# A change to a kernel

A Trainium2 kernel in raw Bass. Each change is traced through the code before it is run; then its result is given, and at the end why.

## The inputs

From the reference program:

~~~python
D_MODEL = 1024
BATCH = 1
SEQ = 512
DEPTH = 1
HEAD_DIM = 64
NSA_HEADS = 8
NSA_KV = 2
SWA_HEADS = 8
SWA_KV = 1
CMP_STRIDE = 16
CMP_LEN = 2 * CMP_STRIDE
CMP_HIDDEN = 256
SEL_LEN = 64
SEL_TOPN = 16
SEL_LOCAL = 2
NSA_WINDOW = 512
SWA_WINDOW = 128
Q_BLOCK = 128
D_FF = 2816
ROPE_THETA = 10000.0
RMS_EPS = 1e-6
FFN_HALF = 0.5
NEG_INF = -1e30
FORCE = 1e9
NSA_Q_W = NSA_HEADS * HEAD_DIM
NSA_KV_W = NSA_KV * HEAD_DIM
NSA_GATE_W = 3 * NSA_HEADS
SWA_Q_W = SWA_HEADS * HEAD_DIM
SWA_KV_W = SWA_KV * HEAD_DIM
IN_WIDTHS = (NSA_Q_W, NSA_KV_W, NSA_KV_W, NSA_KV_W, NSA_KV_W, NSA_KV_W, NSA_KV_W, NSA_GATE_W,
             SWA_Q_W, SWA_KV_W, SWA_KV_W, D_MODEL, D_MODEL)
DEPTH_2 = 2
DN_HEADS = 4
DN_DK = 128
DN_DV = 128
DN_QK = DN_HEADS * DN_DK
DN_V = DN_HEADS * DN_DV
DN_CONV = 5
CHUNK = 64
N_DIR = 2
CF_WIDTH = 512
CF_CONV = 31
N_BRANCH = 2
EPS = 1e-6
D_IN = sum(SIZES)
_drawn_inputs = setup_inputs
def setup_inputs(seed=0):
    out = dict(first_inputs(seed))
    for name, value in second_inputs(seed + 1).items():
        if name != "x":
            out[name + "_2"] = value
    return out
def setup_inputs(seed=0):
    import zlib
    import numpy as np
    out = dict(_drawn_inputs(seed))
    spreads = {}
    factors = {'norm_ffn1': 5.194,
     'norm_mix': 8.0,
     'cmp_pe_k': 8.0,
     'cmp_pe_v': 11.509,
     'swa_sinks': 41.733,
     'norm_ffn2': 6.222,
     'cf_conv_b_2': 5.419,
     'cf_ln_w_2': 3.728,
     'cf_ln_b_2': 8.0,
     'gate_b_2': 8.0,
     'dn_norm_w_2': 3.007}
    for name, (base, spread) in spreads.items():
        noise = np.random.default_rng([zlib.crc32(name.encode()), seed]).standard_normal(out[name].shape)
        drawn = base * np.exp(spread * noise) if base else spread * noise
        out[name] = jnp.asarray(drawn.astype(out[name].dtype))
    for name, factor in factors.items():
        out[name] = (out[name] * factor).astype(out[name].dtype)
    return out
~~~

## The kernel

This version passes the check below. Parts that the changes do not touch are left out, as marked.

~~~python
from collections import namedtuple
import numpy as np
import concourse.bass as bass
from concourse import mybir
F32 = mybir.dt.float32
F32R = mybir.dt.float32r
I32 = mybir.dt.int32
U8 = mybir.dt.uint8
ALU = mybir.AluOpType
ACT = mybir.ActivationFunctionType
AX = mybir.AxisListType
P = 128
S = 512
NT = S // P
# ... lines 15 to 21 left out
SCALE = HD ** -0.5
CMP_N = 31
DN_H = 4
# ... lines 25 to 58 left out
BASE = 32
LEVELS = [BASE, 32, 64]
PLACES = {
# ... lines 62 to 132 left out
    "roots": (199296, [P, S], F32),
    "dl": (199296, [P, 2, 6, S], F32),
    "prod": (223872, [P, 2, S], F32),
# ... lines 136 to 144 left out
    "z_cu": (215680, [P, 4, S], F32),
    "fh": (141952, [P, 8, S], F32R),
    "fl": (199296, [P, 8, S], F32R),
}
Memory = namedtuple("Memory", [*PLACES, "ps"])
SIGNALS = (
    "wlo nl_even nl_odd unit xl xh whi eps len_sum len_root spread in_par total sums norm_row rn g_scaled "
# ... lines 152 to 161 stand in the diff
def col(m, name, i=0, n=1):
    return m.cols[:, COLS[name][0] + i:COLS[name][0] + i + n]
def lcl(m, l, name, i=0, n=1):
    return m.lcols[:, l, LCOLS[name][0] + i:LCOLS[name][0] + i + n]
def mat(m, name):
    return m.mats[:, MATS.index(name), :]
def heads4(row):
    return row.unsqueeze(2).broadcast_to([P, DN_H, P])
def all_heads(t):
    return t.unsqueeze(1).broadcast_to([P, DN_H, P])
# ... lines 172 to 174 left out
def delta_buffers(m, d):
    at, st = (per_head(m.rt[:, 2 * d + r, :]) for r in range(2))
# ... lines 177 to 233 left out
Z_BANKS = (6, 7, 4)
# ... lines 235 to 258 left out
def tap_plan():
    done, plan = [0, 0, 0], []
    for c, n in enumerate((1, 2, 4, 2)):
# ... lines 262 to 276 left out
def tensor_engine(pe, m, s):
    ps = m.ps
    ident = mat(m, "ident")
    lands = 0
    def multiply(u, t, out, hi, lo, first, last):
        wh, wl = m.whi[:, u % RING, t * P:(t + 1) * P], m.wlo[:, u % RING, t * P:(t + 1) * P]
# ... lines 283 to 295 stand in the diff
            if token_norm is not None and k == 5:
                norm_rows(token_norm)
        ins.then_inc(s.unit)
    def first_units(u, outs, e, hi=m.xh, lo=m.xl):
        if e == 0:
            very_first_units(u, outs)
            return
        pe.wait_ge(s.wlo, u + 2)
        for k in range(KD):
            pe.wait_ge(s.xl, 8 * X_EVENT[e] + k + 1)
            for n in range(2):
                ins = multiply(u + n, k, outs[n], hi[:, k, :], lo[:, k, :], k == 0, k == KD - 1)
                if k == KD - 1:
                    ins.then_inc(s.unit)
    def very_first_units(u, outs):
        for k in range(KD):
            pe.wait_ge(s.xh, k + 1)
            for n in range(2):
                if k == 0:
                    pe.wait_ge(s.whi, u + n + 1)
                pe.matmul(outs[n], m.whi[:, (u + n) % RING, k * P:(k + 1) * P], m.xh[:, k, :], start=k == 0, stop=False)
        pe.wait_ge(s.wlo, u + 2)
        for k in range(KD):
            for n in range(2):
                pe.matmul(outs[n], m.wlo[:, (u + n) % RING, k * P:(k + 1) * P], m.xh[:, k, :], start=False, stop=False)
        for k in range(KD):
            pe.wait_ge(s.xl, k + 1)
            for n in range(2):
                ins = pe.matmul(outs[n], m.whi[:, (u + n) % RING, k * P:(k + 1) * P], m.xl[:, k, :], start=False,
# ... lines 325 to 327 left out
    def warm_up():
        pe.wait_ge(s.eps, 1)
        for n in range(WARM):
            pe.matmul(ps[:, 7, 0:P], m.ups[:, 0, 0:P], m.ups[:, 0, 0:P], start=True, stop=True)
    def sum_rows(out, rows):
        for n, row in enumerate(rows):
            ins = pe.matmul(out, mat(m, "ones"), row, start=n == 0, stop=n == len(rows) - 1)
        return ins
    def four_sums(out, rows):
        for r in range(4):
            ins = pe.matmul(out[32 * r:32 * r + 32], mat(m, "ones")[:, 0:32], rows[:, r, :], start=True, stop=True)
        ins.then_inc(s.len_sum)
    def spread(count, where):
        pe.wait_ge(s.len_root, count)
# ... lines 342 to 347 stand in the diff
            pe.wait_ge(s.in_par, 32)
        pe.wait_ge(s.total, TOTALS[e])
        sum_rows(ps[:, 6, :], [m.rt[:, 3, :]]).then_inc(s.sums)
    def token_sums(e):
        rows = [m.rt[:, 3, :]] if e == 3 else [m.rt[:, 3, :], square_row(m, 6, KD - 1)]
        pe.wait_ge(s.total, TOTALS[e] - (len(rows) - 1))
        for r, row in enumerate(rows):
# ... lines 355 to 357 left out
            for j in range(NT):
                out = ps[:, 6, j:j + 1] if e == 3 else ps[:, j, 0:1]
                ins = pe.matmul(out, row[:, j * P:(j + 1) * P], mat(m, "ones")[:, 0:1], start=r == 0, stop=r == len(rows) - 1)
        ins.then_inc(s.sums)
    def norm_rows(e):
        pe.wait_ge(s.rms, e + 1)
        for bank in (6,) if e == 3 else (6, 5):
            for j in range(NT):
                ins = pe.matmul(ps[:, bank, j * P:(j + 1) * P], token_norms(m)[:, j:j + 1].broadcast_to([P, P]), ident,
# ... lines 367 to 410 left out
    def rotate(u):
# ... lines 412 to 416 left out
        if u in ROPE_AT:
            pe.wait_ge(s.xr, ROPE_AT[u] + 1)
            pe.matmul(out, mat(m, "rot"), m.xr[:, u % 2, :], start=True, stop=True).then_inc(s.rot)
# ... lines 420 to 424 left out
    def mixer_projections():
# ... lines 426 to 445 left out
        for u in range(2, 16):
# ... lines 447 to 467 left out
            if u == 9:
                pe.wait_ge(s.kc_raw, 1)
                pe.matmul(ps[:, 6, 64:126], mat(m, "rot"), m.hid2[:, 0, 0:62], start=True, stop=True).then_inc(s.kc_rot)
# ... lines 471 to 620 left out
    def layer(l):
# ... lines 622 to 632 left out
        for k in range(KD):
# ... lines 634 to 638 left out
            pe.matmul(out, m.wabh[:, k, :], m.xh[:, k, :], start=k == 0, stop=False)
            pe.matmul(out, m.wabl[:, k, :], m.xh[:, k, :], start=False, stop=False)
            ins = pe.matmul(out, m.wabh[:, k, :], m.xl[:, k, :], start=False, stop=k == KD - 1)
        ins.then_inc(s.ab)
        def keys_by_keys(out, t):
            ts = slice(t * P, (t + 1) * P)
            for n in range(DN_H):
                ins = pe.matmul(out[:, n * P:(n + 1) * P], m.qkv[:, 4 + n, ts], m.qkv[:, 4 + n, ts], start=True,
                                stop=True)
            return ins
        for j in range(12):
# ... lines 650 to 653 left out
            x_unit(u0 + L_QKV + j, ps[:, j % 4, :])
            if j == 0:
                pe.wait_ge(s.ab_raw, l + 1)
                for t in range(NT):
                    ins = pe.transpose(ps[:, 4, 16 * t:16 * t + 16], m.acc[0:16, 2, t * P:(t + 1) * P], ident[0:16, 0:16])
                ins.then_inc(s.ab_t)
            if j == 5:
                pe.wait_ge(s.sq_qkv, 8 * l + 4)
                four_sums(ps[:, 6, :], m.rt)
# ... lines 663 to 669 stand in the diff
                g = m.small[:, 8]
                pe.matmul(ps[:, 4, 0:16], mat(m, "tri_f"), g[:, :, 0:4], start=True, stop=True)
                pe.matmul(ps[:, 4, 16:32], mat(m, "tri_b"), g[:, :, 4:8], start=True, stop=True)
                pe.matmul(ps[:, 4, 32:64], mat(m, "ones"), g, start=True, stop=True).then_inc(s.cum)
                for t in range(3):
                    ins = keys_by_keys(ps[:, 5 + t, :], t)
                ins.then_inc(s.d_kk)
            if j == 10:
# ... lines 678 to 680 left out
                for d in range(2):
                    pe.matmul(ps[:, 6 + d, :], mat(m, "quad"),
                              m.pick[:, 16 * d:16 * d + 16, :].rearrange("p b c -> p (b c)"), start=True, stop=True)
                pe.matmul(ps[:, 4, :], mat(m, "quad"), m.pick_b[:].rearrange("p b c -> p (b c)"), start=True,
                          stop=True).then_inc(s.d_pre)
        for n in range(LEAD_UNITS):
# ... lines 687 to 689 left out
                pe.wait_ge(s.l2, 8 * l + 8)
                first_products(l, 0)
            gate_tiles(l, n, 0, KD)
            if n == 0:
                pe.wait_ge(s.sq_qkv, 8 * l + 8)
                pe.wait_ge(s.qconv, 12 * l + 9)
# ... lines 696 to 724 stand in the diff
            pe.wait_ge(s.wlo, u + 1)
            if n >= 2:
                pe.wait_ge(s.filled, 24 * l + n - 1)
        for t in range(t0, t1):
            ins = multiply(u, t, ps[:, 6 + n % 2, :], m.xh[:, t, :], m.xl[:, t, :], t == 0, t == KD - 1)
        if t1 == KD:
# ... lines 731 to 739 left out
    def first_products(l, i):
        for d, at, X, b, ts, t in chunk(l, i):
            tri = mat(m, "tri_f" if d == 0 else "tri_b")
            g = m.small[:, 8, t, 4 * d:4 * d + 4]
            if i:
                pe.wait_ge(s.d_snew, at - 1)
                pe.wait_ge(s.d_vns, at - 1)
            heads(lambda n, hs: pe.matmul(X[0][:, hs], g[:, n:n + 1].broadcast_to([P, P]), tri, start=True,
# ... lines 748 to 764 left out
    def delta(l):
# ... lines 766 to 769 left out
        for i in range(NT):
# ... lines 771 to 775 left out
            for d, at, X, b, ts, t in both:
                if i:
                    pe.wait_ge(s.d_onew, at - 1)
                pe.wait_ge(s.d_t, level_event(nl, at, 1))
                heads(lambda n, hs: pe.transpose(X[2][:, hs], b.T[:, n, :], ident)).then_inc(s.d_u)
            if i:
                fill(i, "decay")
            for lv in range(1, nl):
                for d, at, X, b, ts, t in both:
                    if lv > 1:
                        pe.wait_ge(s.d_att, at + 1)
                        pe.wait_ge(s.d_t, level_event(nl, at, lv))
                        heads(lambda n, hs: pe.transpose(X[1][:, hs], b.T[:, n, :], ident)).then_inc(s.d_u)
                        pe.wait_ge(s.d_ys, level_event(nl - 1, at, lv - 1))
                    else:
                        pe.wait_ge(s.d_qd, at + 1)
                        pe.wait_ge(s.d_at, at + 1)
                    if lv == 1:
                        half_products(X[0], b.AT, b.T).then_inc(s.d_y)
                    if lv == 1:
                        heads(lambda n, hs: pe.matmul(X[1][:, hs], m.qkv[:, 4 + n, ts], m.qkv[:, n, ts], start=True,
                                                      stop=True)).then_inc(s.d_qk)
                if lv > 1:
                    quarter_products([(X[0], b.AT, b.T, d, 1 - d) for d, at, X, b, ts, t in both]).then_inc(s.d_y, 2)
                fill(i, f"level{lv}")
                for d, at, X, b, ts, t in both:
                    pe.wait_ge(s.d_us, level_event(nl, at, lv))
                    pe.wait_ge(s.d_ys, level_event(nl - 1, at, lv))
# ... lines 804 to 808 left out
            for d, at, X, b, ts, t in both:
                heads(lambda n, hs: pe.transpose(X[0][:, hs], m.qkv[:, 4 + n, ts], ident)).then_inc(s.d_ttk)
            for d, at, X, b, ts, t in both:
                pe.wait_ge(s.d_t, level_event(nl, at, nl))
                heads(lambda n, hs: pe.transpose(X[1][:, hs], b.T[:, n, :], ident)).then_inc(s.d_u)
                heads(lambda n, hs: pe.transpose(X[2][:, hs], m.qkv[:, 8 + n, ts], ident)).then_inc(s.d_ttv)
# ... lines 815 to 828 left out
            for d, at, X, b, ts, t in both:
                pe.wait_ge(s.d_vns, at + 1)
# ... lines 831 to 853 left out
def scalar_engine(act, m, s):
    ps = m.ps
    eps = m.epsc[:, 0:1]
# ... lines 857 to 862 left out
    def then(ins):
        act.wait_ge(s.act_step, step(ins))
    def weights_upto(u):
        nonlocal split
        while split < min(u, N_UNITS):
            slot = split % RING
            act.wait_ge((s.raw0, s.raw1, s.raw2, s.raw3)[slot], 16 * (split // RING + 1))
            act.copy(m.whi[:, slot, :], m.raw[:, slot, :]).then_inc(s.whi)
            split += 1
    def x_high(e, k):
        hi = m.xh if e < 3 else m.fh
# ... lines 874 to 878 left out
        if e < 6:
            act.activation(hi[:, k, :], m.h[:, k, :], ACT.Copy, scale=x_gain(m, e)(k)).then_inc(s.xh)
    def square(e, k):
# ... lines 882 to 888 left out
        scale = m.wfin[:, k:k + 1] if e == 3 else 1.0
# ... lines 890 to 895 left out
        act.activation(out, of, ACT.Sqrt, bias=m.epsc[:, 9:10] if e == 3 else eps, scale=1.0 / D).then_inc(s.root)
# ... lines 897 to 990 left out
    def attention(call):
# ... lines 992 to 995 left out
        def exponents(n):
# ... lines 997 to 1004 left out
            for hh in range(2):
                ins = act.activation(m.pr[:, p, hh * S:hh * S + w], ps[:, 2 * p + hh, 0:w], ACT.Exp,
                                     bias=nm[:, hh:hh + 1], scale=SCALE, accum_out=sm[:, hh:hh + 1])
# ... lines 1008 to 1010 left out
        def evacuate(n):
# ... lines 1012 to 1018 left out
            act.copy(m.pt[:, n % 2, 0, 0:w], ps[:, 5, 0:w]).then_inc(s.pt0)
        def gates(slot):
            for n, t0, t1 in GATE_SLOTS[call][slot]:
                if t0 == 0:
                    weights_upto(u0 + n + AHEAD + 1)
                if t1 == KD:
# ... lines 1025 to 1029 left out
                    act.copy(m.gates[:, 4 * call + n, :], ps[:, 4, :]).then_inc(s.gate_row)
        def compressed_turn(pair):
            act.wait_ge(s.cturn, 2 * call + pair + 1)
            for hh in range(2):
                act.copy(m.ptc[0:31, hh, :], ps[0:31, 5 + hh, :]).then_inc(s.ptc)
        if nsa:
            act.wait_ge(s.csub, call + 1)
            e = m.ce[:].rearrange("p c h i n -> p (c h i) n")[:, :, 0:CMP_N]
            act.activation(e, e, ACT.Exp, scale=SCALE).then_inc(s.cexp)
# ... lines 1039 to 1043 left out
        for n in range(turns):
# ... lines 1045 to 1049 left out
            if call == 3 and n == turns // 2:
                act.wait_ge(s.o_new, 2)
                for k in range(2):
                    act.copy(m.mx_h[:, k, :], m.qall[:, k, :]).then_inc(s.mix_hi)
            if n in (turns // 2 - 1, turns - 1) and not (call == 3 and n == turns - 1):
                act.wait_ge(s.pv, first + n + 1)
                act.copy(m.qall[:, 2 * call + pair, :], ps[:, 7, :]).then_inc(s.o_new)
# ... lines 1057 to 1059 left out
    def merge(g):
        mixer = g == 0
        u0 = U0_MIX + 32 if mixer else U0_LAYER[g - 1] + L_OUT
        if mixer:
            act.wait_ge(s.o_new, 7)
            act.wait_ge(s.unit, u0)
            for k in range(2, KD):
                if k == 5:
                    act.copy(m.gates[:, 15, :], ps[:, 4, :]).then_inc(s.gate_row)
                    act.wait_ge(s.pv, A_FIRST[4])
                    act.copy(m.qall[:, 7, :], ps[:, 7, :]).then_inc(s.o_new)
                if k == 7:
                    act.wait_ge(s.o_new, 8)
                act.copy(m.xh[:, k, :], m.qall[:, k, :]).then_inc(s.mix_hi)
        y = m.m1_y if mixer else m.m2_y
        for c in range(KD):
            p = c % 2
            weights_upto(u0 + c + AHEAD + 1)
            if mixer:
                if c >= 2:
                    act.wait_ge(s.ysum, c - 1)
                act.wait_ge(s.gate_scaled, 2 * c + 2)
                for r in range(2):
                    act.activation(m.m1_sg[:, p, r, :], m.gates[:, 2 * c + r, :], ACT.Sigmoid).then_inc(s.sg)
# ... lines 1084 to 1086 left out
            act.copy(y[:, 2 * c, :], m.rt[:, p, :]).then_inc(s.yh)
# ... lines 1088 to 1101 left out
    def shared_tap(l, k):
        src, w = m.up[:, 3, k:k + S], lcl(m, l, "cf_w", CF_TAPS * 3 + k)
        if k == 0:
            act.activation(m.cu[:, 3, :], src, ACT.Identity, bias=lcl(m, l, "cf_b", 3), scale=w).then_inc(s.prod)
        else:
            if k >= 3:
                act.wait_ge(s.shared, 30 * l + k - 2)
            act.activation(m.prod[:, k % 2, :], src, ACT.Copy, scale=w).then_inc(s.prod)
    def gate_unit(l, n):
        u = gate_unit_at(l, n)
        act.wait_ge(s.unit, u + 1)
        bias = lcl(m, l, "gate_b", 8 * (n % 2) + n // 2)
        act.activation(m.sg[:, n, :], ps[:, 6 + n % 2, :], ACT.Sigmoid, bias=bias).then_inc(s.filled)
    def layer(l):
# ... lines 1116 to 1121 left out
        for c in range(4):
            weights_upto(u0 + 2 * c + AHEAD + 1)
            act.wait_ge(s.g_scaled, 2 * NF + 4 * l + c + 1)
            act.activation(m.acc[:, c % 2, :], m.acc[:, c % 2, :], ACT.Sigmoid).then_inc(s.glu_sig)
            weights_upto(u0 + 2 * c + AHEAD + 3)
            for k in range(4 * c, 4 * c + 4) if c < 2 else ():
                act.wait_ge(s.y, 8 * l + k + 1)
                act.copy(m.xh[:, k, :], m.rt[:, k % 4, :]).then_inc(s.nh)
# ... lines 1130 to 1132 left out
        act.copy(m.acc[0:16, 2, :], ps[0:16, 4, :]).then_inc(s.ab_raw)
        act.wait_ge(s.up, 4 * l + 4)
        act.wait_ge(s.zero, l + 1)
        def qkv_silu(j):
            act.wait_ge(s.qconv, 12 * l + j + 1)
            act.activation(m.qkv[:, QKV_ORDER[j], :], m.acc[:, j % 2, :], ACT.Silu).then_inc(s.qkv)
            if j < 8:
                act.wait_ge(s.qkv, 12 * l + j + 1)
                sq = m.rt[:, j, :] if j < 4 else m.sqq[:, j - 4, :]
                act.activation(sq, m.qkv[:, QKV_ORDER[j], :], ACT.Square).then_inc(s.sq_qkv)
        def inverse_lengths(count, bank, scale):
            act.wait_ge(s.len_sum, count)
            then(act.activation(ps[:, bank, :], ps[:, bank, :], ACT.Ln, bias=eps, scale=scale))
            act.activation(m.roots[:], ps[:, bank, :], ACT.Exp, scale=-0.5).then_inc(s.len_root)
        def diagonal_blocks(t, bank):
            for q in range(P // BASE):
                rows = slice(q * BASE, (q + 1) * BASE)
                ins = act.copy(m.kk[rows, 4 * t:4 * t + 4, :], per_head(ps[rows, bank, :])[:, :, rows])
            return ins
# ... lines 1152 to 1158 stand in the diff
                act.wait_ge(s.ab_t, l + 1)
                ab = ps[:, 4, 0:16 * NT].rearrange("p (t n) -> p t n", t=NT)
                act.activation(m.small[:, 9], ab[:, :, 8:16], ACT.Sigmoid)
                act.activation(m.small[:, 7, 0, :], lcl(m, l, "a_log", 0, 8), ACT.Exp).then_inc(s.decay)
            if j == 3:
                act.wait_ge(s.soft_dve, 2 * l + 1)
                act.activation(m.small[:, 2], m.small[:, 1], ACT.Exp, scale=-1.0).then_inc(s.soft_act)
            if j == 5:
                act.wait_ge(s.soft_dve, 2 * l + 2)
                act.activation(m.small[:, 5], m.small[:, 3], ACT.Ln).then_inc(s.soft_act)
            if j < POOL_TAPS_QKV:
                shared_tap(l, j)
            if j == 9:
                act.wait_ge(s.cum, l + 1)
                cum = m.dsm[:, 0].rearrange("p t (d n) -> p d t n", d=2)
                act.copy(cum, ps[:, 4, 0:32].rearrange("p (d t n) -> p d t n", d=2, t=NT))
                act.copy(m.dsm[:, 1], ps[:, 4, 32:64].rearrange("p (t n) -> p t n", t=NT)).then_inc(s.cum_s)
# ... lines 1176 to 1179 left out
            if j == 11:
                act.wait_ge(s.d_min, l + 1)
                act.activation(m.blk_l[:], m.blk_l[:], ACT.Exp).then_inc(s.d_dec)
                act.wait_ge(s.d_kk, 8 * l + 2 * l + 2)
                diagonal_blocks(3, 5).then_inc(s.kk_read)
        qkv_silu(11)
# ... lines 1186 to 1192 stand in the diff
                act.wait_ge(s.cum_d, 2 * l + 1)
                act.activation(m.dsm[:, 4], m.dsm[:, 4], ACT.Exp).then_inc(s.cum_s)
            if n == FIRST_PRODUCTS:
                decays(l, 0)
            gate_unit(l, n)
        delta(l)
        def z_unit(n):
            u = u0 + L_Z + n
            weights_upto(u + AHEAD + 1)
            act.wait_ge(s.unit, u + 1)
            z = m.z_o if n < 4 else m.z_cu
            act.activation(z[:, n % 4, :] if n < 7 else ps[:, Z_BANKS[1], :], ps[:, Z_BANKS[n % 3], :], ACT.Silu).then_inc(s.filled)
        def split_rows(k):
            src = m.o[:, k, :] if k < 4 else m.cu[:, k - 4, :]
            act.wait_ge(s.z_used, 8 * l + k + 1)
            act.copy(m.fh[:, k, :], src).then_inc(s.mix_hi)
        weights_upto(u0 + L_Z + AHEAD + 1)
        act.wait_ge(s.d_onew, 8 * l + 8)
        act.wait_ge(s.d_snew, 8 * l + 8)
        for c in range(4):
# ... lines 1213 to 1222 stand in the diff
        z_unit(4)
        z_unit(5)
# ... lines 1225 to 1233 stand in the diff
            act.activation(m.cu[:, c, :], m.cu[:, c, :], ACT.Silu, bias=lcl(m, l, "ln_b", c),
                           scale=lcl(m, l, "ln_w", c)).then_inc(s.cu_silu)
        for k in range(4, 7):
            split_rows(k)
        weights_upto(u0 + L_OUT + AHEAD)
        z_unit(7)
        act.wait_ge(s.z_used, 8 * l + 8)
        act.copy(m.fh[:, 7, :], ps[:, Z_BANKS[1], :]).then_inc(s.mix_hi)
        weights_upto(u0 + L_OUT + AHEAD + 1)
    def decays(l, i):
        if i == 0:
            act.wait_ge(s.cum_d, 2 * l + 2)
        for d, at, X, b, t in chunk(l, i):
# ... lines 1247 to 1250 left out
            for n in range(DN_H):
                ins = act.activation(b.DT[:, n, :], X[0][:, n, :], ACT.Relu, bias=cum[:, n:n + 1], scale=-1.0)
            then(ins)
            act.activation(b.DT, b.DT, ACT.Exp, scale=-1.0).then_inc(s.d_dec)
            act.activation(b.qd, X[0], ACT.Exp).then_inc(s.d_qd)
# ... lines 1256 to 1258 left out
    def delta(l):
# ... lines 1260 to 1271 left out
        act.wait_ge(s.cum_s, 3 * l + 3)
        for i in range(NT):
# ... lines 1274 to 1277 left out
            for lv in range(1, nl):
                for d, at, X, b, t in both:
                    act.wait_ge(s.d_y, level_event(nl - 1, at, lv))
                    act.copy(b.Y, X[0]).then_inc(s.d_ys)
# ... lines 1282 to 1289 left out
            for d, at, X, b, t in both:
                act.wait_ge(s.d_ttv, at + 1)
                act.copy(b.vt, X[2]).then_inc(s.d_vt)
            fill(i, "last")
            fill(i, "keys")
            for d, at, X, b, t in both:
                act.wait_ge(s.d_vn, at + 1)
                act.copy(b.vn, X[1]).then_inc(s.d_vns)
# ... lines 1298 to 1305 left out
    act.wait_ge(s.eps, 1)
# ... lines 1307 to 1318 left out
    act.wait_ge(s.eps, 2)
# ... lines 1320 to 1323 left out
    for k in (6, 7):
        act.activation(m.h[:, k, :], m.h[:, k, :], ACT.Copy, scale=col(m, "final2", k)).then_inc(s.h_scaled)
    root(6)
    norm_rows(6)
def vector_engine(dve, m, s):
    ps = m.ps
# ... lines 1330 to 1337 left out
    def then(ins):
        settle(step(ins))
    def x_low(e, k):
        hi, lo = (m.xh, m.xl) if e < 3 else (m.fh, m.fl)
        dve.wait_ge(s.xh, 8 * X_EVENT[e] + k + 1)
        dve.scalar_tensor_tensor(out=lo[:, k, :], in0=m.h[:, k, :], scalar=x_gain(m, e)(k), in1=hi[:, k, :].bitcast(F32),
                                 op0=ALU.mult, op1=ALU.subtract).then_inc(s.xl)
    def add_square(e, k):
# ... lines 1346 to 1349 left out
        dve.tensor_tensor(m.rt[:, 3, :], m.rt[:, 3, :], square_row(m, e, k), ALU.add).then_inc(s.total)
# ... lines 1351 to 1375 left out
        then(dve.scalar_tensor_tensor(out=r, in0=a[2], scalar=-c1, in1=a[1], op0=ALU.mult, op1=ALU.add))
        then(dve.scalar_tensor_tensor(out=r, in0=a[2], scalar=-c2, in1=r, op0=ALU.mult, op1=ALU.add))
        then(dve.scalar_tensor_tensor(out=r, in0=a[2], scalar=-c3, in1=r, op0=ALU.mult, op1=ALU.add))
        then(dve.tensor_scalar(r, r, shift * two_pi, float(np.float32(np.pi)), ALU.add, ALU.min))
        dve.tensor_scalar(r, r, -float(np.float32(np.pi)), None, ALU.max).then_inc(s.angle)
    def ffn(f):
# ... lines 1382 to 1384 left out
        def middle(i):
            hi, lo = mid_parts(m, i)
            dve.wait_ge(s.mh, NF * f + i + 1)
            dve.tensor_tensor(lo, m.mid[:, i, :], hi.bitcast(F32), ALU.subtract).then_inc(s.ml)
# ... lines 1389 to 1417 left out
    def mixer_projections():
# ... lines 1419 to 1422 left out
        for w in range(2):
# ... lines 1424 to 1427 left out
            for g in range(2):
                for par in range(2):
                    rows = slice(64 * g, 64 * g + 64)
# ... lines 1431 to 1587 left out
    def mixer_low(k):
        hi, lo = mixer_parts(m, k)
        dve.wait_ge(s.mix_hi, k + 1)
        dve.tensor_tensor(lo, m.qall[:, k, :], hi.bitcast(F32), ALU.subtract).then_inc(s.mix_lo)
    def merge(g):
# ... lines 1593 to 1598 left out
        for c in range(KD):
            p, bank = c % 2, 2 * (c % 2)
            if mixer:
                dve.wait_ge(s.sg, 2 * c + 2)
            else:
                dve.wait_ge(s.filled, 24 * g - 24 + (2 * c + 2))
            dve.wait_ge(s.unit, u0 + c + 1)
            sg = [m.m1_sg[:, p, r, :] if mixer else m.sg[:, 2 * c + r, :] for r in range(2)]
# ... lines 1607 to 1610 left out
            dve.tensor_tensor(y, sg[0], sg[1], ALU.add).then_inc(s.ysum)
            dve.wait_ge(s.yh, 8 * g + c + 1)
# ... lines 1613 to 1640 left out
    def layer(l):
        u0 = U0_LAYER[l]
        inverse((3, 5)[l])
        dve.wait_ge(s.zero, l + 1)
        def normed(k):
# ... lines 1646 to 1652 left out
            if k % 2 == 0:
                dve.wait_ge(s.nh, 8 * l + k + 1)
                dve.tensor_tensor(m.xl[:, k, :], y, m.xh[:, k, :].bitcast(F32), ALU.subtract).then_inc(s.nl_even)
        tapped = {}
        def cf_tap(c, k):
# ... lines 1658 to 1665 left out
            else:
                ins.then_inc(s.conv)
        for c in range(4):
# ... lines 1669 to 1675 left out
            dve.wait_ge(s.glu_sig, 4 * l + c + 1)
# ... lines 1677 to 1684 left out
        def tok8(c):
            return c.unsqueeze(1).broadcast_to([P, NT, 8])
        def softplus(n):
# ... lines 1688 to 1691 left out
            elif n == 1:
                dve.wait_ge(s.ab_read, l + 1)
                then(dve.tensor_scalar(v[1], v[0], -1.0, None, ALU.mult))
                dve.tensor_tensor(v[1], v[0], v[1], ALU.max).then_inc(s.soft_dve)
            elif n == 2:
                dve.wait_ge(s.soft_act, 2 * l + 1)
                dve.tensor_scalar(v[3], v[2], 1.0, None, ALU.add).then_inc(s.soft_dve)
            elif n == 3:
                dve.wait_ge(s.soft_dve, 2 * l + 2)
                then(dve.tensor_scalar(v[4], v[3], -1.0, 1e-30, ALU.add, ALU.add))
                t = step(dve.reciprocal(v[4], v[4]))
                dve.wait_ge(s.soft_act, 2 * l + 2)
                settle(t)
                then(dve.scalar_tensor_tensor(out=v[5], in0=v[5], scalar=1e-30, in1=v[4], op0=ALU.add, op1=ALU.mult))
            elif n == 4:
                then(dve.tensor_tensor(v[5], v[5], v[2], ALU.mult))
                then(dve.scalar_tensor_tensor(out=v[5], in0=v[0], scalar=0.0, in1=v[5], op0=ALU.max, op1=ALU.add))
                dve.scalar_tensor_tensor(out=m.small[:, 8], in0=v[5], scalar=-1.0, in1=tok8(v[7][:, 0, :]),
# ... lines 1710 to 1716 stand in the diff
        spot = mat(m, "spot")[:, 0:BASE].unsqueeze(1).unsqueeze(2).broadcast_to([P, NT, DN_H, BASE])
        def bank(n):
            return ps[:, n, :].rearrange("p (t n c) -> p t n c", t=NT, n=DN_H)
        def pick_rows():
            dve.wait_ge(s.cum_s, 3 * l + 1)
            for d in range(2):
                dve.tensor_tensor(blocks(m.pick, d), per_block(cum[:, d]), spot, ALU.mult)
            dve.tensor_tensor(blocks(m.pick_b, 0), per_block(beta[:, 1]), spot, ALU.mult).then_inc(s.picked)
            dve.tensor_tensor(m.dsm[:, 4], m.dsm[:, 1], m.dsm[:, 0], ALU.subtract).then_inc(s.cum_d)
# ... lines 1726 to 1732 left out
        def block_matrices():
            dve.wait_ge(s.d_dec, 9 * l + 1)
# ... lines 1735 to 1742 left out
        def eliminate(u):
            n = BASE - 1 - u
            out = m.outer[:, 0:u * n].rearrange("p (c r) -> p c r", c=u)
            row, column = m.blk_t[:, 0:u, u:u + 1], m.blk_t[:, u:u + 1, u + 1:]
# ... lines 1747 to 1754 left out
        for j in range(12):
# ... lines 1756 to 1760 left out
            if j >= 2:
                dve.wait_ge(s.qkv, 12 * l + j - 1)
# ... lines 1763 to 1788 left out
        for u in range(1, BASE - 1):
            eliminate(u)
            if u == 6:
                dve.wait_ge(s.cum_s, 3 * l + 2)
                dve.tensor_scalar(m.dsm[:, 2], m.dsm[:, 2], -1.0, None, ALU.mult).then_inc(s.cum_d)
            if u == 8:
                for n in range(4):
                    unit_length(4 + n, n)
        inverse_blocks()
# ... lines 1798 to 1804 stand in the diff
            dst, z = (m.o[:, n, :], m.z_o[:, n, :]) if n < 4 else (m.cu[:, n - 4, :], m.z_cu[:, n - 4, :])
            dve.wait_ge(s.filled, 24 * l + GATE_UNITS + n + 1)
            if n < 4:
                dve.wait_ge(s.o_dn, 4 * l + n + 1)
            else:
                dve.wait_ge(s.cu_silu, 4 * l + n - 3)
            dve.tensor_tensor(dst, dst, z, ALU.mult).then_inc(s.z_used)
        def low_part(n):
            src = m.o[:, n, :] if n < 4 else m.cu[:, n - 4, :]
            dve.wait_ge(s.mix_hi, 8 * l + 8 + n + 1)
# ... lines 1815 to 1831 stand in the diff
                low_part(n - 1)
        low_part(6)
        last = ps[:, Z_BANKS[1], :]
        dve.wait_ge(s.filled, 24 * l + GATE_UNITS + 8)
        dve.wait_ge(s.cu_silu, 4 * l + 4)
        dve.tensor_tensor(last, m.cu[:, 3, :], last, ALU.mult).then_inc(s.z_used)
        dve.wait_ge(s.mix_hi, 8 * l + 16)
        dve.wait_ge(s.z_used, 8 * l + 8)
# ... lines 1840 to 1843 left out
    def decayed_keys(l, i):
        for d, at, X, b, t in chunk(l, i):
            dve.wait_ge(s.d_dec, after_base(1, l, at))
            dve.wait_ge(s.d_kk, after_base(2, l, at))
            dve.scalar_tensor_tensor(out=b.AT, in0=X[1], scalar=-1.0, in1=b.DT, op0=ALU.mult,
                                     op1=ALU.mult).then_inc(s.d_at)
    def decayed_scores(l, i):
        for d, at, X, b, t in chunk(l, i):
            dve.wait_ge(s.d_qk, at + 1)
            dve.tensor_tensor(b.DT, X[1], b.DT, ALU.mult).then_inc(s.d_att)
    def triangles(l, i):
        for d, at, X, b, t in chunk(l, i):
            tri = mat(m, "tri_f" if d == 0 else "tri_b")
            dve.wait_ge(s.d_att, at + 1)
            dve.tensor_tensor(b.DT, b.DT, all_heads(tri), ALU.mult)
    def start_inverse(l, i, d):
# ... lines 1860 to 1864 left out
        dve.copy_predicated(b.T.rearrange("p h (q c) -> p h q c", c=BASE),
                            mask.broadcast_to([P, DN_H, P // BASE, BASE]), w).then_inc(s.d_t)
    def delta(l, cf_tap):
        nl = len(LEVELS)
        taps = list(DELTA_TAPS)
        def conv(point):
# ... lines 1871 to 1874 left out
        for i in range(NT):
# ... lines 1876 to 1880 left out
            for lv in range(1, nl + 1):
                for d, at, X, b, t in both:
                    be = m.small[:, 9, t, 4 * d:4 * d + 4]
                    dve.wait_ge(s.d_u, level_event(nl, at, lv))
# ... lines 1885 to 1892 left out
                if lv < nl:
                    for d, at, X, b, t in both:
                        dve.wait_ge(s.d_uy, level_event(nl - 1, at, lv))
                        dve.copy_predicated(b.T, all_heads(m.levels[:, d, lv, :]), X[2]).then_inc(s.d_t)
# ... lines 1897 to 1907 left out
            for d, at, X, b, t in both:
                o = m.o[:, :, t * P:(t + 1) * P]
                dve.wait_ge(s.d_o, at + 1)
                if i < 2:
                    dve.tensor_copy(o, X[2]).then_inc(s.d_onew)
                else:
                    dve.tensor_tensor(o, o, X[2], ALU.add).then_inc(s.d_onew)
# ... lines 1915 to 1918 left out
                dve.tensor_tensor(b.St, b.St, X[0], ALU.add).then_inc(s.d_snew)
# ... lines 1920 to 1923 left out
    dve.memset(m.epsc[:, 0:1], EPS).then_inc(s.eps)
# ... lines 1925 to 1930 left out
    dve.tensor_tensor(m.epsc[:, 1:9], col(m, "norm_final", 0, 8), lcl(m, 0, "norm", 0, 8), ALU.mult).then_inc(s.eps)
# ... lines 1932 to 1936 left out
    dve.wait_ge(s.eps, 2)
# ... lines 1938 to 1946 left out
def pool_engine(pool, m, s):
# ... lines 1948 to 1956 left out
    def x_low(l):
        for k in range(1, KD, 2):
            if k >= 5:
                weights_upto(U0_LAYER[l] + AHEAD + (k + 5) // 2)
            pool.wait_ge(s.nh, 8 * l + k + 1)
            pool.tensor_tensor(m.xl[:, k, :], m.rt[:, k % 4, :], m.xh[:, k, :].bitcast(F32),
                               ALU.subtract).then_inc(s.nl_odd)
    def beside_norm(l):
# ... lines 1965 to 1968 left out
        pool.tensor_copy(m.wabh[:], wab).then_inc(s.zero)
        pool.wait_ge(s.zero, l + 1)
        pool.tensor_tensor(m.wabl[:], wab, m.wabh[:].bitcast(F32), ALU.subtract).then_inc(s.wab_lo)
    def shared_tap(l, k):
        pool.wait_ge(s.prod, 31 * l + k + 1)
        if k > 1:
            pool.wait_ge(s.shared, 30 * l + k - 1)
        if k:
            pool.tensor_tensor(m.cu[:, 3, :], m.cu[:, 3, :], m.prod[:, k % 2, :], ALU.add).then_inc(s.shared)
    def delta(l):
# ... lines 1979 to 1983 left out
        for i in range(NT):
            both = [(d, 8 * l + 2 * i + d, delta_buffers(m, d), i if d == 0 else NT - 1 - i) for d in range(2)]
            for d, at, b, t in both:
                if i:
                    pool.wait_ge(s.d_vn, at - 1)
                else:
                    pool.wait_ge(s.qkv, 12 * l + 12)
                    pool.wait_ge(s.l2, 8 * l + 8)
                pool.tensor_copy(b.T, all_heads(mat(m, "ident"))).then_inc(s.d_t0)
            for d, at, b, t in both:
                pool.wait_ge(s.d_qd, at + 1)
                pool.tensor_tensor(b.qd, b.qd, m.qkv[:, 0:4, t * P:(t + 1) * P], ALU.mult).then_inc(s.d_q)
# ... lines 1996 to 2067 left out
    m = Memory(*places, nc.alloc_psum_tensor("ps", [P, 8, S], F32))
# ... lines 2069 to 2076 left out
def layout(x):
# ... lines 2078 to 2098 left out
    for l in range(N_LAYER):
        w = x["w_in_2"][l]
        qkv, za, al, bl, val, glu, zb, gt = np.split(w, np.cumsum((1536, 512, 8, 8, 512, 512, 512)), axis=1)
# ... lines 2102 to 2177 left out
~~~

## The check

Each version is built for the chip and then run in the instruction-level simulator with its race detector on. The run must end, and the outputs must be finite and agree with the reference within bounds. A version can fail by a data race, a semaphore race, a deadlock, NaN or inf, wrong values, a read of memory that it has not written, or a refusal by the build. The simulator fills memory that was never written with NaN and refuses most reads of bytes that still belong to an earlier tile.

## Change 1, to the kernel above

~~~diff
--- before.py
+++ after.py
@@ -152,10 +152,10 @@
     "u_scaled ml down rope vtok xr rot vxr vturn blk z1 in_mix cmp1 hidden kc2 cmp2 kc_raw kc_rot kcc "
     "vc_raw gate_row cmask expd score probs pt0 pt1 ptc turned o_new pv cw cturn vcc gts cscore ysum mix_lo "
     "h_new yl up wab_lo ab qconv ab_raw ab_t sq_qkv ab_read decay gl l2 cum d_kk kk_read picked d_pre d_min "
-    "filled o_sq conv shared mean cu_sq var o_dn d_snew d_vns d_onew d_t d_u d_att d_ys d_qd d_at d_y d_qk "
+    "filled o_sq conv shared cu_sq o_dn d_snew d_vns d_onew d_t d_u d_att d_ys d_qd d_at d_y d_qk "
     "d_us d_uy d_ttk d_ttv d_kd d_s0 d_ks d_rest d_vn d_s d_q d_o act_step raw0 raw1 raw2 raw3 in_h0 in_h1 "
     "in_h2 in_h3 square root sil mid mh angle trig poly tanh gts_sig negmax csub cexp mix_hi "
-    "gate_scaled sg yh prod glu_sig y nh zero qkv soft_dve soft_act cum_s d_dec cum_d z_used cu_c root_cu cu_n "
+    "gate_scaled sg yh prod glu_sig y nh zero qkv soft_dve soft_act cum_s d_dec cum_d z_used cu_c cu_n "
     "cu_silu d_vt dve_step rms d_st h_scaled d_t0 h_out h_end out_dma "
 )
 Signals = namedtuple("Signals", SIGNALS.split())
@@ -283,13 +283,15 @@
         pe.matmul(out, wh, hi, start=first, stop=False)
         pe.matmul(out, wh, lo, start=False, stop=False)
         return pe.matmul(out, wl, hi, start=False, stop=last)
-    def x_unit(u, out, hi=m.xh, lo=m.xl, normed=None, token_norm=None):
+    def x_unit(u, out, hi=m.xh, lo=m.xl, normed=None, token_norm=None, between={}):
         pe.wait_ge(s.wlo, u + 1)
         for k in range(KD):
             if normed is not None and k % 2 == 0:
                 pe.wait_ge(s.nl_even, 4 * normed + k // 2 + 1)
             elif normed is not None:
                 pe.wait_ge(s.nl_odd, 4 * normed + k // 2 + 1)
+            if k in between:
+                between[k]()
             ins = multiply(u, k, out, hi[:, k, :], lo[:, k, :], k == 0, k == KD - 1)
             if token_norm is not None and k == 2:
                 token_sums(token_norm)
@@ -342,6 +344,18 @@
         for r, bank in enumerate(where):
             one = mat(m, "spot")[32 * r:32 * r + 32, 0:1].broadcast_to([32, P])
             ins = pe.matmul(ps[:, bank, :], one, m.roots[32 * r:32 * r + 32, :], start=True, stop=True)
+        ins.then_inc(s.spread)
+    def quarter_sums(out, rows):
+        for n, row in enumerate(rows):
+            for q in range(NT):
+                ins = pe.matmul(out[32 * q:32 * q + 32, 0:P], mat(m, "ones")[:, 0:32], row[:, q * P:(q + 1) * P],
+                                start=n == 0, stop=n == len(rows) - 1)
+        ins.then_inc(s.len_sum)
+    def quarter_spread(count):
+        pe.wait_ge(s.len_root, count)
+        for q in range(NT):
+            one = mat(m, "spot")[32 * q:32 * q + 32, 0:1].broadcast_to([32, P])
+            ins = pe.matmul(ps[:, q, 0:P], one, m.roots[32 * q:32 * q + 32, 0:P], start=True, stop=True)
         ins.then_inc(s.spread)
     def norm(e):
         if e == 0:
@@ -663,7 +677,7 @@
             if j == 6:
                 pe.wait_ge(s.ab_read, l + 1)
                 pe.wait_ge(s.decay, l + 1)
-                spread(3 * l + 1, (6, 7, 5, 4))
+                spread(5 * l + 1, (6, 7, 5, 4))
             if j == 8:
                 pe.wait_ge(s.gl, l + 1)
                 pe.wait_ge(s.l2, 8 * l + 4)
@@ -696,29 +710,34 @@
                 four_sums(ps[:, 0, :], m.sqq)
             if n == 1:
                 pe.wait_ge(s.qconv, 12 * l + 12)
-                spread(3 * l + 2, range(4))
+                spread(5 * l + 2, range(4))
         delta(l)
-        def z_unit(n):
+        def z_unit(n, between={}):
             u = u0 + L_Z + n
             pe.wait_ge(s.filled, 24 * l + GATE_UNITS + n - (1 if n < 2 else 2))
-            x_unit(u, ps[:, Z_BANKS[n % 3], :])
+            x_unit(u, ps[:, Z_BANKS[n % 3], :], between=between)
+        def means():
+            pe.wait_ge(s.conv, 3 * l + 3)
+            pe.wait_ge(s.shared, 30 * l + 30)
+            quarter_sums(ps[:, 5, :], [m.cu[:, c, :] for c in range(4)])
+        def mean_rows():
+            pe.wait_ge(s.o_dn, 4 * l + 4)
+            quarter_spread(5 * l + 4)
         z_unit(0)
         z_unit(1)
         pe.wait_ge(s.o_sq, 4 * l + 4)
         four_sums(ps[:, 0, :], m.rt)
         z_unit(2)
-        spread(3 * l + 3, range(4))
+        spread(5 * l + 3, range(4))
         z_unit(3)
-        pe.wait_ge(s.conv, 3 * l + 3)
-        pe.wait_ge(s.shared, 30 * l + 30)
-        sum_rows(ps[:, 5, :], [m.cu[:, c, :] for c in range(4)]).then_inc(s.mean)
-        z_unit(4)
+        z_unit(4, {2: means, 4: mean_rows})
         z_unit(5)
         pe.wait_ge(s.cu_sq, 4 * l + 4)
-        sum_rows(ps[:, 5, :], [m.rt[:, c, :] for c in range(4)]).then_inc(s.var)
+        quarter_sums(ps[:, 5, :], [m.rt[:, c, :] for c in range(4)])
         z_unit(6)
+        quarter_spread(5 * l + 5)
         z_unit(7)
-        pe.wait_ge(s.o_dn, 4 * l + 4)
+        pe.wait_ge(s.cu_n, 4 * l + 4)
     def gate_tiles(l, n, t0, t1):
         u = U0_LAYER[l] + L_GATE + n
         if t0 == 0:
@@ -1152,7 +1171,7 @@
         for j in range(12):
             weights_upto(u0 + L_QKV + j + AHEAD + 1)
             if j == 6:
-                inverse_lengths(3 * l + 1, 6, 1.0)
+                inverse_lengths(5 * l + 1, 6, 1.0)
             if j:
                 qkv_silu(j - 1)
             if j == 1:
@@ -1186,7 +1205,7 @@
         for n in range(LEAD_UNITS):
             weights_upto(u0 + L_GATE + n + AHEAD + 1)
             if n == 0:
-                inverse_lengths(3 * l + 2, 0, 1.0)
+                inverse_lengths(5 * l + 2, 0, 1.0)
                 act.wait_ge(s.cum_s, 3 * l + 1)
                 act.activation(m.dsm[:, 2], m.dsm[:, 0], ACT.Exp).then_inc(s.cum_s)
                 act.activation(m.dsm[:, 3], m.dsm[:, 1], ACT.Exp)
@@ -1213,10 +1232,12 @@
             act.activation(m.rt[:, c, :], m.o[:, c, :], ACT.Square).then_inc(s.o_sq)
         z_unit(0)
         z_unit(1)
-        inverse_lengths(3 * l + 3, 0, 1.0 / P)
+        inverse_lengths(5 * l + 3, 0, 1.0 / P)
         z_unit(2)
         z_unit(3)
         weights_upto(u0 + L_Z + 4 + AHEAD + 1)
+        act.wait_ge(s.len_sum, 5 * l + 4)
+        act.copy(m.roots[:, 0:P], ps[:, 5, 0:P]).then_inc(s.len_root)
         for c in range(4):
             act.wait_ge(s.cu_c, 4 * l + c + 1)
             act.activation(m.rt[:, c, :], m.cu[:, c, :], ACT.Square).then_inc(s.cu_sq)
@@ -1225,9 +1246,9 @@
         for k in range(4):
             split_rows(k)
         weights_upto(u0 + L_Z + 6 + AHEAD + 1)
-        act.wait_ge(s.var, l + 1)
-        then(act.activation(ps[:, 5, :], ps[:, 5, :], ACT.Ln, bias=eps, scale=1.0 / (4 * P)))
-        act.activation(ps[:, 5, :], ps[:, 5, :], ACT.Exp, scale=-0.5).then_inc(s.root_cu)
+        act.wait_ge(s.len_sum, 5 * l + 5)
+        then(act.activation(ps[:, 5, 0:P], ps[:, 5, 0:P], ACT.Ln, bias=eps, scale=1.0 / (4 * P)))
+        act.activation(m.roots[:, 0:P], ps[:, 5, 0:P], ACT.Exp, scale=-0.5).then_inc(s.len_root)
         z_unit(6)
         for c in range(4):
             act.wait_ge(s.cu_n, 4 * l + c + 1)
@@ -1710,7 +1731,7 @@
                                          op0=ALU.mult, op1=ALU.mult).then_inc(s.gl)
         def unit_length(n, bank):
             tile = QKV_ORDER[n]
-            dve.wait_ge(s.spread, 3 * l + 1 + n // 4)
+            dve.wait_ge(s.spread, 5 * l + 1 + n // 4)
             dve.scalar_tensor_tensor(out=m.qkv[:, tile, :], in0=m.qkv[:, tile, :], scalar=P ** -0.5 if tile < 4 else 1.0,
                                      in1=ps[:, bank, :], op0=ALU.mult, op1=ALU.mult).then_inc(s.l2)
         cum, beta = (t.rearrange("p t (d n) -> p d t n", d=2) for t in (m.dsm[:, 0], m.small[:, 9]))
@@ -1798,7 +1819,7 @@
         dve.wait_ge(s.cum_s, 3 * l + 3)
         delta(l, cf_tap)
         for c in range(4):
-            dve.wait_ge(s.spread, 3 * l + 3)
+            dve.wait_ge(s.spread, 5 * l + 3)
             dve.scalar_tensor_tensor(out=m.o[:, c, :], in0=m.o[:, c, :], scalar=lcl(m, l, "dn_w"), in1=ps[:, c, :],
                                      op0=ALU.mult, op1=ALU.mult).then_inc(s.o_dn)
         def times_z(n):
@@ -1815,17 +1836,20 @@
             dve.wait_ge(s.z_used, 8 * l + n + 1)
             dve.tensor_tensor(m.fl[:, n, :], src, m.fh[:, n, :].bitcast(F32), ALU.subtract).then_inc(s.mix_lo)
         dve.wait_ge(s.conv, 3 * l + 3)
-        dve.wait_ge(s.mean, l + 1)
+        dve.wait_ge(s.spread, 5 * l + 4)
+        quarters = ps[:, 0:4, 0:P]
         for c in range(4):
-            dve.scalar_tensor_tensor(out=m.cu[:, c, :], in0=ps[:, 5, :], scalar=-1.0 / (4 * P), in1=m.cu[:, c, :],
+            cu = m.cu[:, c, :].rearrange("p (q n) -> p q n", q=NT)
+            dve.scalar_tensor_tensor(out=cu, in0=quarters, scalar=-1.0 / (4 * P), in1=cu,
                                      op0=ALU.mult, op1=ALU.add).then_inc(s.cu_c)
         for n in range(4):
             times_z(n)
         for n in range(4):
             low_part(n)
-        dve.wait_ge(s.root_cu, l + 1)
+        dve.wait_ge(s.spread, 5 * l + 5)
         for c in range(4):
-            dve.tensor_tensor(m.cu[:, c, :], m.cu[:, c, :], ps[:, 5, :], ALU.mult).then_inc(s.cu_n)
+            cu = m.cu[:, c, :].rearrange("p (q n) -> p q n", q=NT)
+            dve.tensor_tensor(cu, cu, quarters, ALU.mult).then_inc(s.cu_n)
         for n in range(4, 7):
             times_z(n)
             if n > 4:
~~~

### Trace

1. Hunks in order.
 - SIGNALS loses `mean`, `var` and `root_cu`.
 - `x_unit` gains `between`, called before tile k.
 - New `quarter_sums` (increments `len_sum`) and `quarter_spread` (waits `len_root`, reads `m.roots[32q:32q+32, 0:P]`, writes banks 0-3 columns 0:P, increments `spread`).
 - Counts of `spread`, `len_sum` and `len_root` go from 3l to 5l in PE, ACT and DVE.
 - PE z part: `means` and `mean_rows` run inside z_unit(4), and the variance sums go to bank 5. `quarter_spread(5l+5)` follows z_unit(6), and the final wait becomes `cu_n`.
 - ACT copies bank 5 to `m.roots[:, 0:P]`, later Ln in bank 5 and Exp into `m.roots[:, 0:P]`.
 - DVE reads `quarters = ps[:, 0:4, 0:P]` through four-way views of `cu`.

2. Do the counters agree? For l=0, `len_sum` rises at j==5 (1), n==0 (2), the o squares (3), means (4), variance (5). ACT waits 1, 2, 3, 4, 5. `len_root` rises from three `inverse_lengths`, the copy and the Exp, so 5. `spread` has waits 1 and 2 in `unit_length` (n//4), then 3, 4, 5. For l=1 the values are 6 to 10. All three advance five per layer, in step.

3. Is the quarter layout right? For q=2, columns 256:384 of each row are summed into partitions 64-95, columns 0:128 of bank 5. Four accumulations are open at once in one bank, each in its own quadrant. The Trainium skill's PSUM page says the bits are cleared per bank and quadrant, so start at n==0 of q=1 leaves q=0 alone. M is 32, so no partial quadrant arises. `quarter_spread` picks one row per quadrant through `spot`, as `spread` does, and puts quarter q into bank q. `quarters` is [P,4,128] and `cu` becomes [P,4,128], with one PSUM input and an SBUF output. Shapes and operands are legal. The four K=32 row tiles write four different banks.

4. Does the interruption harm z_unit(4)? Its bank is `Z_BANKS[1]` = 7. `means` writes bank 5 and `mean_rows` banks 0-3. The open group in bank 7 is untouched, and `ins` is still the k=7 multiply when `then_inc(s.unit)` is attached.

5. Can z_unit(4) block for ever? At k=4 PE waits `len_root` 5l+4. ACT reaches the copy after z_unit(3), whose unit PE finished, and after `weights_upto(u0 + L_Z + 4 + AHEAD + 1)`, which stood there before and follows the wait for unit 3. The copy waits `len_sum` 5l+4, posted at k=2. `o_dn` 4l+4 comes from DVE before its `spread` 5l+4 wait. No printed cycle appears.

6. Are the PSUM banks safe?
 - Banks 0-3: DVE's `o_dn` reads end before `mean_rows` through the `o_dn` wait.
 - The `cu_c` reads precede the second spread by `cu_c`, `cu_sq`, `len_sum` 5l+5, `len_root` 5l+5.
 - The `cu_n` reads precede the output units by `pe.wait_ge(s.cu_n, 4 * l + 4)`.
 - Bank 5: the copy is finished before the variance sums, through `len_root` 5l+4, `spread`, `cu_c` and `cu_sq`. Ln to Exp is held by `then`.

7. Is `m.roots` free when ACT writes it? The first write follows spread 5l+3's reads, since `len_sum` 5l+4 is incremented by a later matmul and matmuls complete in program order. The second follows the quarter spread of 5l+4 likewise. That settles readers under the name `roots`, but not aliases. PLACES gives `"roots": (199296, [P, S], F32)` and `"fl": (199296, [P, 8, S], F32R)`. So `roots` spans bytes 199296 to 201344, and `fl[:, 0, :]` is the same 2048 bytes. The Exp's `m.roots[:, 0:P]` covers the first 512 of them, which are `fl[:, 0, 0:128]`.

8. Who writes `fl[:, 0, :]`, and when? DVE's order is `cu_c` four times, `times_z` 0-3, `low_part` 0-3, then `dve.wait_ge(s.spread, 5 * l + 5)`. `low_part(0)` executes `dve.tensor_tensor(m.fl[:, n, :], ...)` after waiting `mix_hi` 8l+9 and `z_used` 8l+1. It therefore lies before DVE's wait for the second spread. The mean copy is safe from it: DVE has already waited `spread` 5l+4, which PE posts after reading the roots.

9. Is the Exp ordered against `low_part(0)`? ACT's sequence is squares, z_unit(4), z_unit(5), `split_rows` 0-3, `weights_upto`, wait `len_sum` 5l+5, Ln, Exp. `split_rows(3)` waits `z_used` 8l+4, which comes from `times_z(3)`, before `low_part(0)` in DVE's stream. `len_sum` 5l+5 needs PE past z_unit(5) and `cu_sq` 4l+4. Neither waits on `mix_lo`. In the other direction, DVE's `low_part(0)` waits only on `split_rows(0)`, earlier than the Exp. No printed wait orders the two writes.

10. And the PE read? `quarter_spread(5l+5)` reads `m.roots[32q.., 0:P]` after `len_root`. DVE's `low_part(0)` is not held behind it either. If DVE is late, the rows spread as 1/std would be low parts of `o`. If DVE is early, `fl[:, 0, 0:128]` holds an inverse deviation where a tiny residual belongs, on all 128 partitions, and nothing printed rewrites it before the output projection. The old code kept the root in bank 5 and so never touched those bytes at this point. Both layers meet this.

11. Other aliases: `dl` and `prod` also lie there. `delta` is over by `d_onew` and `d_snew` 8l+8, and `shared` 30l+30 is waited in `means` before the copy, so the `prod` products are consumed. `z_cu` starts at 215680, the end of `fl`; no overlap with `roots`.

12. Removed signals: every printed use of `mean`, `var` and `root_cu` is replaced. The left-out lines cannot be checked for others.

13. Weighing: counters, shapes, banks and liveness close. The fault is the second use of `m.roots`, an ACT write and a PE read of bytes that DVE writes as `fl[:, 0, :]` with no order between them. The race detector should meet this on any schedule; corrupted values are the consequence behind it. The forecast is a data race in SBUF.

Verdict before the run: it fails with a data race (chance of passing: 4 in 100).

### Result

The version failed with a data race.

~~~text
RaceCondition: Single-core race (core 0)
WRITE(roots_120) without proper synchronization with prior op WRITE(fl_134) which is DVE instruction #1303, but this WRITE is only synchronized with DVE instructions through #1302.
Prior Instruction I-16715 : DVE TensorTensor wait:S[s_z_used]>=1 out=[dt.float32r@fl_134_set:[[4096, 128], [1, 512]]] in=[dt.float32@o_111_set:[[2048, 128], [1, 512]], dt.float32@fh_133_set:[[4096, 128], [1, 512]]] op=AluOpType.subtract  update:S[s_mix_lo]++1
Current Instruction I-13325 : ACT Activation wait:S[s_act_step]>=14 out=[dt.float32@roots_120_set:[[512, 128], [1, 128]]] in=[dt.float32@ps_set+2560:[[4096, 128], [1, 128]], 0, -0.5, 0] func=ActivationFunctionType.Exp  update:S[s_len_root]++1
~~~

## Trying a fix

Steps 8 to 10 found it: DVE #1303, I-16715, is `low_part(0)` of layer 0 writing `fl_134`. ACT I-13325 is the Exp from bank 5 (`ps_set+2560`) into `roots_120`, ordered only through DVE #1302. The low parts must follow PE's second spread.

~~~diff
--- before.py
+++ after.py
@@ -1845,10 +1845,10 @@
         for n in range(4):
             times_z(n)
-        for n in range(4):
-            low_part(n)
         dve.wait_ge(s.spread, 5 * l + 5)
         for c in range(4):
             cu = m.cu[:, c, :].rearrange("p (q n) -> p q n", q=NT)
             dve.tensor_tensor(cu, cu, quarters, ALU.mult).then_inc(s.cu_n)
+        for n in range(4):
+            low_part(n)
         for n in range(4, 7):
             times_z(n)
~~~

DVE now writes `fl[:, 0, :]` only after `spread` 5l+5, hence after ACT's Exp and PE's reads of `roots`. The low parts keep their order, so `mix_lo` counts are unchanged. Nothing printed on the way to that spread waits on `mix_lo`: `z_used` comes from `times_z`, which stays ahead. The remaining risk is a left-out wait, or another fault the first one hid in the new bank traffic. Chance of passing: 86 in 100.

The patched version passed the check.

The run confirms that nothing else fails the check; the patched version was not run on a chip. The patch cures the fault and keeps the change. It gives up the slot of `low_part` 0-3 before the wait for `spread` 5l+5, though only `low_part(0)` shares bytes with `m.roots[:, 0:P]`. "must follow PE's second spread" is too strong: scratch free of overlap would also do. No other printed place needs mending.

## Why change 1 failed

The rule comes from the message: a write must be synchronized with another engine's earlier write of the same bytes. Before the change, the last `roots` write of a layer, in `inverse_lengths`, came before `fl` was filled, since `low_part` follows the wait for `spread` 3l+3.

A chip could be harmed, depending on timing: the engines synchronize only through semaphores. `low_part(0)` before the Exp loses 128 columns of `fl` (not run); between the Exp and the matmul read it spoils the spread rows (not run).

The trace in hindsight. The deciding steps are 7 to 10, and they hold.

Step 11 says "`dl` and `prod` also lie there"; that is true of `dl` and false of `prod`. `dl` is at 199296, 24576 bytes long, ending at 223872; `prod` starts at 223872 and overlaps neither `roots` nor `fl`.

The doubt about `mean`, `var` and `root_cu` in left-out lines (step 12) is settled: the patched version has the same signal list. The pass also supports steps 2 to 6, in the simulator only.

To carry over. When a change moves an intermediate into an existing scratch buffer at a new time, compare its byte range with every buffer placed there. For each access to those bytes, find what orders it with the new write; for each write to them, find also what orders it with the new read.
